# A change to a kernel

A Trainium2 kernel in raw Bass. Each change is traced through the code before it is run; then its result is given, and at the end why.

## The inputs

From the reference program:

~~~python
D_MODEL = 1024
BATCH = 1
SEQ = 256
DEPTH = 1
GRID_W = 64
N_DIFF_HEADS = 4
DIFF_HEAD_DIM = 64
DIFF_V_DIM = 2 * DIFF_HEAD_DIM
ROPE_THETA = 500000.0
ROPE_DIM = DIFF_HEAD_DIM // 4
Q_BLOCK = 128
N_NA_HEADS = 8
NA_HEAD_DIM = 64
NA_KR_MAX = 8
NA_KC = 16
A_QK_W = N_DIFF_HEADS * 2 * DIFF_HEAD_DIM
A_V_W = N_DIFF_HEADS * DIFF_V_DIM
B_W = N_NA_HEADS * NA_HEAD_DIM
IN_W = 2 * A_QK_W + A_V_W + 3 * B_W + 2 * D_MODEL
PEER_HEADS = 8
PEER_N_KEYS = 128
PEER_N_EXPERTS = PEER_N_KEYS * PEER_N_KEYS
PEER_QUERY_DIM = 256
PEER_TOPK = 16
PEER_TOKEN_BLOCK = 128
EPS = 1e-6
kernel_name = "hybrid_diffattn_natten_peer_block"
_drawn_inputs = setup_inputs
def setup_inputs(seed: int = 0) -> dict:
    key = jax.random.key(seed)
    ks = jax.random.split(key, 20)
    f32 = jnp.float32
    nrm = lambda k, shape, scale: jax.random.normal(k, shape, f32) * scale
    return {
        "x": nrm(ks[0], (BATCH, SEQ, D_MODEL), 1.0),
        "w_in": nrm(ks[1], (DEPTH, D_MODEL, IN_W), D_MODEL ** -0.5),
        "w_proj_a": nrm(ks[2], (DEPTH, A_V_W, D_MODEL), A_V_W ** -0.5),
        "w_proj_b": nrm(ks[3], (DEPTH, B_W, D_MODEL), B_W ** -0.5),
        "w_out": nrm(ks[4], (DEPTH, D_MODEL, D_MODEL), D_MODEL ** -0.5),
        "norm_mix": 1.0 + nrm(ks[5], (DEPTH, D_MODEL), 0.02),
        "norm_ffn": 1.0 + nrm(ks[6], (DEPTH, D_MODEL), 0.02),
        "norm_final": 1.0 + nrm(ks[7], (D_MODEL,), 0.02),
        "lambda_q1": nrm(ks[8], (DEPTH, DIFF_HEAD_DIM), 0.1),
        "lambda_k1": nrm(ks[9], (DEPTH, DIFF_HEAD_DIM), 0.1),
        "lambda_q2": nrm(ks[10], (DEPTH, DIFF_HEAD_DIM), 0.1),
        "lambda_k2": nrm(ks[11], (DEPTH, DIFF_HEAD_DIM), 0.1),
        "diff_subln": 1.0 + nrm(ks[12], (DEPTH, DIFF_V_DIM), 0.02),
        "na_rpb": nrm(ks[13], (DEPTH, N_NA_HEADS, 2 * NA_KR_MAX - 1, 2 * NA_KC - 1), 0.1),
        "peer_w_query": nrm(ks[14], (DEPTH, D_MODEL, PEER_HEADS * PEER_QUERY_DIM), D_MODEL ** -0.5),
        "peer_sub_keys": nrm(ks[15], (DEPTH, PEER_HEADS, 2, PEER_N_KEYS, PEER_QUERY_DIM // 2), (PEER_QUERY_DIM // 2) ** -0.5),
        "peer_u": nrm(ks[16], (DEPTH, PEER_N_EXPERTS, D_MODEL), D_MODEL ** -0.5),
        "peer_v": nrm(ks[17], (DEPTH, PEER_N_EXPERTS, D_MODEL), 0.5),
    }
def setup_inputs(seed=0):
    import zlib
    import numpy as np
    out = dict(_drawn_inputs(seed))
    spreads = {}
    factors = {'norm_final': 2.866, 'lambda_k1': 4.413, 'lambda_q2': 4.713}
    for name, (base, spread) in spreads.items():
        noise = np.random.default_rng([zlib.crc32(name.encode()), seed]).standard_normal(out[name].shape)
        drawn = base * np.exp(spread * noise) if base else spread * noise
        out[name] = __import__('jax').numpy.asarray(drawn.astype(out[name].dtype))
    for name, factor in factors.items():
        out[name] = (out[name] * factor).astype(out[name].dtype)
    return out
~~~

## The kernel

This version passes the check below. Parts that the changes do not touch are left out, as marked.

~~~python
from contextlib import ExitStack
import numpy as np
import concourse.bass as bass
from concourse import mybir
F32 = mybir.dt.float32
F32R = mybir.dt.float32r
BF16 = mybir.dt.bfloat16
U32 = mybir.dt.uint32
ALU = mybir.AluOpType
ACT = mybir.ActivationFunctionType
AX_X = mybir.AxisListType.X
P = 128
T = 256
TB = T // P
D = 1024
C = D // P
DH = 64
HA = 4
HB = 8
GRID_W, KC, KR_MAX = 64, 16, 8
ROWS = T // GRID_W
PH, NK, TOPK = 8, 128, 16
HP = PH * 2
EPS = 1e-6
LAM_INIT = 0.8 - 0.6 * float(np.exp(-0.0))
SCALE = DH ** -0.5
SINK = -3.0e38
MASKED = -1.0e30
T_QA, T_KA, T_VA = 0, HA, 2 * HA
T_QB = 3 * HA
T_KB, T_VB = T_QB + 4, T_QB + 8
T_GATE = T_QB + 12
T_PROJ = T_GATE + 16
T_OUT = T_PROJ + C
T_QUERY = T_OUT + C
T_U = T_QUERY + HP
NE_TILES = NK
T_V = T_U + NE_TILES
T_END = T_V + NE_TILES
RAW = 4
RING = 4
# ... lines 42 to 49 stand in the diff
    CONST[_name] = (_at, _at + _n)
    _at += _n
N_CONST = _at
def unit_slot(n):
# ... lines 54 to 59 stand in the diff
    return dve(t), len(same)
def build(nc, stream, vrows, const, cols, keys, bias, lamv, gfin, h1_dram, a_dram, out):
    with ExitStack() as top:
        def psum(name, shape):
            return top.enter_context(nc.psum_tensor(name, shape, F32))
        def sem(name):
            return top.enter_context(nc.semaphore(name))
# ... lines 67 to 74 stand in the diff
            xT = sbs(front, "xT", [P, C, T])
            rstd = sbs(front, "rstd", [P, T])
            with ExitStack() as mixer:
                qkT = sbs(mixer, "qkT", [P, 16, T])
                gates = sbs(mixer, "gates", [P, 16, T])
                vtok = sbs(mixer, "vtok", [P, TB, 8, P])
                biasm = sbs(mixer, "biasm", [P, TB, HB, T])
# ... lines 82 to 94 left out
            with ExitStack() as router:
# ... lines 96 to 109 left out
                eq = sbs(router, "eq", [P, PH * TOPK, TOPK])
# ... lines 111 to 123 stand in the diff
        with ExitStack() as uphase:
            xhi = sbs(uphase, "xhi", [P, C, T], F32R)
            xlo = sbs(uphase, "xlo", [P, C, T], F32R)
            routeT = sbs(uphase, "routeT", [P, 3, T])
# ... lines 128 to 141 stand in the diff
        pO = [psum("pO0", [P, 512]), psum("pO1", [P, 512])]
        pSS = psum("pSS", [P, 2, 512])
        pS = [pSS[:, 0, :], pSS[:, 1, :]]
        pT = [psum("pT0", [P, 512]), psum("pT1", [P, 512])]
# ... lines 146 to 152 stand in the diff
        lo_ready = sem("lo_ready")
        tile_done = sem("tile_done")
        evac_act = sem("evac_act")
        evac_dve = sem("evac_dve")
        dve_order = sem("dve_order")
        act_order = sem("act_order")
        squares = sem("squares")
        ssq_done = sem("ssq_done")
        meansq = sem("meansq")
        root = sem("root")
        normed = sem("normed")
        norm_hi = sem("norm_hi")
        norm_lo = sem("norm_lo")
# ... lines 166 to 170 left out
        bias_masked = sem("bias_masked")
# ... lines 172 to 192 left out
        h1_stored = sem("h1_stored")
        key_scores = sem("key_scores")
        sbank_taken = sem("sbank_taken")
        pick_max = sem("pick_max")
        pick_exp = sem("pick_exp")
# ... lines 198 to 200 left out
        onehot_ready = sem("onehot_ready")
        g_done = sem("g_done")
        gelu_done = sem("gelu_done")
        a_stored = [sem(f"a_stored{s}") for s in range(2)]
        a_landed = [sem(f"a_landed{s}") for s in range(4)]
        final_landed = sem("final_landed")
# ... lines 207 to 214 stand in the diff
        out_stored = sem("out_stored")
        block = top.enter_context(nc.Block())
# ... lines 217 to 239 stand in the diff
                    load(g * RAW + s, s, stream[bass.ds(g * RAW + s, 1)])
            sp.wait_ge(h1_taken, 4)
            sp.dma_start(h1_dram, h1tok[:]).then_inc(h1_stored, 16)
            with sp.Fori(T_U // RAW, T_V // RAW) as g:
                for s in range(RAW):
# ... lines 245 to 277 stand in the diff
                act.wait_ge(raw_landed[s], turn * 16)
                if isinstance(t, int) and t < RING:
# ... lines 280 to 286 stand in the diff
            def norm(k, full, sq):
                act.wait_ge(meansq, k)
                act.activation(rstd[:], rstd[:], ACT.Sqrt).then_inc(root, 1)
# ... lines 290 to 312 stand in the diff
                    act.wait_ge(max_ready, n + 1)
# ... lines 314 to 325 left out
                if k in (T_GATE, T_GATE + 1, T_PROJ - 3, T_PROJ - 2):
                    j = {T_GATE: 0, T_GATE + 1: 1, T_PROJ - 3: 2, T_PROJ - 2: 3}[k]
                    act.wait_ge(y_full, j + 1)
                    half, b = j // 2, j % 2
                    act.activation(yhi[:, half * HA:(half + 1) * HA, b * P:(b + 1) * P], yf[:], ACT.Copy).then_inc(y_hi, 1)
            for k in range(T_PROJ, T_QUERY):
                hi_at(k + LEAD)
                if k < T_OUT:
# ... lines 334 to 349 stand in the diff
                if turns is not None:
                    act.wait_ge(a_stored[s2], turns)
                act.activation(ast[s2][:], pO[s2][:, 0:T], ACT.Gelu).then_inc(evac_act, 1)
            def store(i, s2, count):
                act.wait_ge(evac_act, count)
                act.dma_start(a_dram[bass.ds(i, 1)] if not isinstance(i, int) else a_dram[i], ast[s2][:]).then_inc(a_stored[s2], 16)
            base = evac_engine(T_U - 1)[1]
            for i in range(8):
                hi_at(T_U + i + LEAD)
                n = i
                act.wait_ge(key_scores, n + 1)
                b, q4 = n // 4, n % 4
# ... lines 362 to 391 stand in the diff
                act.activation(ghi[s % 2][:], wfull[s % 2][:], ACT.Copy).then_inc(ghi_ready, 1)
            with act.Fori(0, NE_TILES // 4 - 1) as g:
                for s in range(4):
                    w_hi(g * 4 + s, s)
                    hi(g * 4 + (s + T_V + LEAD), (s + LEAD) % RING, g + (T_V // RAW + (s + LEAD) // RAW + 1))
# ... lines 397 to 404 stand in the diff
            def link(ins):
                order[0] += 1
                ins.then_inc(dve_order, 1)
                dve.wait_ge(dve_order, order[0])
            def norm(k, gain0, full):
                dve.wait_ge(ssq_done, k)
# ... lines 411 to 426 stand in the diff
            dve.wait_ge(lam_exps, 1)
# ... lines 428 to 435 stand in the diff
                dve.wait_ge(probs_turned, n + 1)
# ... lines 437 to 462 left out
            for k in range(T_PROJ + 1):
# ... lines 464 to 467 left out
                    link(dve.tensor_tensor(rtmp[:, 0, :], qkT[:, k, :], K("cos"), ALU.mult))
                    dve.wait_ge(rot_done, k + 1)
                    link(dve.tensor_tensor(rtmp[:, 1, :], pM[k % 2][:, 0:T], K("sin"), ALU.mult))
# ... lines 471 to 485 left out
                for n in units_at(k, 0):
                    dve.wait_ge(scores_done, n + 1)
                    if n < UNITS_A:
                        link(dve.tensor_reduce(mx[:, n, :], pSS[:, :, 0:T], AX_X, ALU.max))
                        dve.tensor_scalar(nmx[:, n, :], mx[:, n, :], -SCALE, None, ALU.mult).then_inc(max_ready, 1)
# ... lines 491 to 497 stand in the diff
                                                 biasm[:, b, 2 * h:2 * h + 2, :], ALU.mult, ALU.add).then_inc(scores_taken, 1)
                        dve.wait_ge(scores_taken, n - UNITS_A + 1)
                        link(dve.tensor_reduce(mx[:, n, :], prob[:, n % 2, :, :], AX_X, ALU.max))
                        dve.tensor_scalar(nmx[:, n, :], mx[:, n, :], -1.0, None, ALU.mult).then_inc(max_ready, 1)
# ... lines 502 to 519 left out
            for k in range(T_PROJ, T_OUT):
# ... lines 521 to 530 left out
                dve.tensor_tensor(mlo[:, j, :], mfull[:, j % 2, :], mhi[:, j, :].bitcast(F32), ALU.subtract).then_inc(m_lo, 1)
                dve.wait_ge(m_lo, j + 1)
            for k in range(T_OUT, T_QUERY):
                j = k - T_OUT
                dve.wait_ge(tile_done, k + 1)
# ... lines 536 to 542 stand in the diff
                dve.tensor_copy(h1tok[:, b, q * 512:(q + 1) * 512], pT[j % 2][:]).then_inc(h1_taken, 1)
            def top16(vals, idx, src, work):
                link(dve.max(vals[:, 0:8], src))
                dve.max_index(idx[:, 0:8], vals[:, 0:8], src)
                link(dve.match_replace(work, vals[:, 0:8], src, SINK))
# ... lines 548 to 583 left out
            def one_hots(k, s):
                def row(a):
                    return routeT[:, a, bass.ds(k * GTOK, GTOK)].unsqueeze(2).to_broadcast([P, GTOK, P])
                io = iota[:].unsqueeze(1).to_broadcast([P, GTOK, P])
                dve.tensor_tensor(onehot[s][:, 1], row(1), io, ALU.is_equal).then_inc(dve_order, 1)
                dve.tensor_tensor(onehot[s][:, 0], row(0), io, ALU.is_equal).then_inc(dve_order, 1)
                dve.wait_ge(dve_order, k * 2 + (order[0] + 2))
# ... lines 591 to 607 stand in the diff
                dve.tensor_tensor(wfull[s % 2][:], aring[s][:], G[:, i, :] if isinstance(i, int) else G[:, bass.ds(i, 1), :], ALU.mult).then_inc(w_ready, 1)
            def low(i, s):
# ... lines 610 to 668 stand in the diff
                    pe.wait_ge(roped, k - 1)
                pe.matmul(pM[k % 2][:, 0:T], K("rot"), qkT[:, k, :], start=True, stop=True).then_inc(rot_done, 1)
# ... lines 671 to 724 left out
            def turn_y(j):
# ... lines 726 to 732 left out
                src = oA if half == 0 else oB
                last = None
# ... lines 735 to 751 stand in the diff
                    scores(n)
# ... lines 753 to 762 left out
            for k in range(T_PROJ, T_OUT):
                tile_wait(k)
                s = k % RING
                for half in range(2):
                    last = split_product(pO[k % 2][:, half * T:(half + 1) * T],
                                         [(whi[s][:, c, :], wlo[s][:, c, :], yhi[:, c, :], ylo[:, c, :]) for c in range(half * HA, (half + 1) * HA)])
                last.then_inc(tile_done, 1)
            pe.wait_ge(m_hi, C)
            pe.wait_ge(m_lo, C)
# ... lines 772 to 778 stand in the diff
                    pe.wait_ge(h1_taken, j - 1)
# ... lines 780 to 790 stand in the diff
            for i in range(8):
                b, q4 = i // 4, i % 4
                if i >= 2:
                    pe.wait_ge(sbank_taken, i - 1)
# ... lines 795 to 801 left out
            def u_tiles(start, stop, with_g):
                with pe.Fori(start // RING, stop // RING) as g:
                    for s in range(RING):
                        i = g * RING + s
                        pe.wait_ge(lo_ready, i + (T_U + 1))
# ... lines 807 to 814 stand in the diff
                            last.then_inc(g_done, 1)
            def turn_route(b):
                pe.wait_ge(routed, b + 1)
# ... lines 818 to 849 stand in the diff
        c[:, CONST[name][0]:CONST[name][1]] = a
    put("ident", np.eye(P, dtype=np.float32))
    put("iota", np.arange(P, dtype=np.float32)[None, :])
    put("ones", 1.0)
    put("iota16", np.arange(16, dtype=np.float32)[None, :])
    rope = DH // 4
    half = rope // 2
    inv = (np.float32(500000.0) ** (-np.arange(0, rope, 2, dtype=np.float32) / np.float32(rope))).astype(np.float32)
    ang = (np.arange(T, dtype=np.float32)[:, None] * inv[None, :]).astype(np.float32)
    rot = np.zeros((P, P), np.float32)
    cos = np.ones((P, T), np.float32)
    sin = np.zeros((P, T), np.float32)
# ... lines 862 to 884 left out
    stream = np.concatenate([tiles(np.asarray(w_in)[0]), tiles(w_proj), tiles(np.asarray(w_out)[0]),
                             tiles(np.asarray(peer_w_query)[0]), tiles(np.asarray(peer_u)[0].T)], axis=0)
    vrows = np.asarray(peer_v)[0].reshape(NE_TILES, P, C, P)
    xT = np.asarray(x)[0].T.reshape(C, P, T).transpose(1, 0, 2)
    cols = np.concatenate([np.asarray(norm_mix)[0].reshape(C, P).T, np.asarray(norm_ffn)[0].reshape(C, P).T,
                           np.asarray(diff_subln)[0].reshape(P, 1)], axis=1)
    keys = np.asarray(peer_sub_keys)[0].reshape(HP, NK, P).transpose(2, 0, 1)
    tok = np.arange(T)
    dr = tok[None, :] // GRID_W - tok[:, None] // GRID_W + KR_MAX - 1
    dc = np.clip(tok[None, :] % GRID_W - tok[:, None] % GRID_W + KC - 1, 0, 2 * KC - 2)
    bias = np.asarray(na_rpb)[0][:, dr, dc].reshape(HB, TB, P, T).transpose(2, 1, 0, 3)
# ... lines 896 to 904 left out
    a_dram = nc.dram_tensor("a_scratch", (NE_TILES, P, T), F32).ap()
# ... lines 906 to 911 left out
~~~

## The check

Each version is built for the chip and then run in the instruction-level simulator with its race detector on. The run must end, and the outputs must be finite and agree with the reference within bounds. A version can fail by a data race, a semaphore race, a deadlock, NaN or inf, wrong values, a read of memory that it has not written, or a refusal by the build. The simulator fills memory that was never written with NaN and refuses most reads of bytes that still belong to an earlier tile. The race detector takes semaphore waits and drains, with what follows from them, as order. Queue order serves between TensorE's matmuls and transposes, except in the row-tile case below; on another engine it does not order a compute instruction's write after an earlier compute instruction's read, whatever the distance. It also counts as data races, when nothing orders them, two engines on one PSUM bank and 32-partition quadrant, reads included; two matmuls from different row tiles of one tiling mode into one bank and quadrant; and two Pool instructions in which different Q7 cores both read or both write the same 16 partitions, the cores being counted from each operand's start partition. A wait on an engine's compute instruction covers its earlier compute instructions. Most reads of SBUF or PSUM bytes last written under another tensor's name are refused, padding included.

## Change 1, to the kernel above

~~~diff
--- before.py
+++ after.py
@@ -42,8 +42,10 @@
 LEAD = 3
 UNITS_A, UNITS_B = 8, 8
 SLOT_A, SLOT_B = T_QB, T_GATE
-U_PLAIN = NE_TILES // 2
-GTOK = T // (NE_TILES - U_PLAIN)
+G_FIRST = 60
+GTOK = 4
+G_STEPS = T // GTOK
+G_END = G_FIRST + G_STEPS
 CONST = {}
 _at = 0
 for _name, _n in (("ident", P), ("iota", P), ("rot", P), ("ones", P), ("cos", T), ("sin", T), ("iota16", 16), ("mask", GRID_W)):
@@ -54,6 +56,12 @@
     return SLOT_A + n if n < UNITS_A else SLOT_B + n - UNITS_A
 def units_at(slot, lag):
     return [n for n in range(UNITS_A + UNITS_B) if unit_slot(n) + lag == slot]
+def token_pair(t):
+    return T_VA <= t < T_QB or T_VB <= t < T_GATE
+def bank_of(t):
+    return (t // 2) % 2 if token_pair(t) else t % 2
+def last_use(t):
+    return max((x for x in range(t) if bank_of(x) == bank_of(t)), default=None)
 def evac_engine(t):
     dve = lambda x: x < T_VA or T_PROJ <= x < T_QUERY
     same = [x for x in range(t + 1) if dve(x) == dve(t)]
@@ -67,8 +75,10 @@
         def sbs(stack, name, shape, dt=F32):
             return stack.enter_context(nc.sbuf_tensor(name, shape, dt))
         raw = [sbs(top, f"raw{s}", [P, C, P]) for s in range(RAW)]
-        whi = [sbs(top, f"whi{s}", [P, C, P], F32R) for s in range(RING)]
-        wlo = [sbs(top, f"wlo{s}", [P, C, P], F32R) for s in range(RING)]
+        whis = sbs(top, "whis", [P, RING, C, P], F32R)
+        wlos = sbs(top, "wlos", [P, RING, C, P], F32R)
+        whi = [whis[:, s] for s in range(RING)]
+        wlo = [wlos[:, s] for s in range(RING)]
         with ExitStack() as front:
             cst = sbs(front, "cst", [P, N_CONST])
             col = sbs(front, "col", [P, 2 * C + 1])
@@ -111,13 +121,14 @@
                 route = sbs(router, "route", [P, TB, 3, PH, TOPK])
                 gsum = sbs(router, "gsum", [P, 2, PH])
                 h1tok = sbs(router, "h1tok", [P, TB, D])
-            small = sbs(front, "small", [P, 1])
+            ones = sbs(front, "ones", [P, P])
         G = sbs(top, "G", [P, NK, T])
         mx = sbs(top, "mx", [P, 16, 2])
         nmx = sbs(top, "nmx", [P, 16, 2])
         zs = sbs(top, "zs", [P, 16, 2])
         rz = sbs(top, "rz", [P, 16, 2])
         lam = sbs(top, "lam", [P, 8])
+        fin = sbs(top, "fin", [P, 8])
         ssA = sbs(top, "ssA", [P, 2, TB * HA])
         ident = sbs(top, "ident", [P, P])
         iota = sbs(top, "iota", [P, P])
@@ -128,14 +139,14 @@
             onehot = [sbs(uphase, f"onehot{s}", [P, 2, GTOK, P]) for s in range(2)]
             ast = [sbs(uphase, f"ast{s}", [P, T]) for s in range(2)]
         with ExitStack() as vphase:
+            htok = sbs(vphase, "htok", [P, TB, D])
+            gf = sbs(vphase, "gf", [P, D])
+            fsq = sbs(vphase, "fsq", [P, D])
+            glo = [sbs(vphase, f"glo{s}", [P, T], F32R) for s in range(2)]
+            vpad = sbs(vphase, "vpad", [P, T])
             aring = [sbs(vphase, f"aring{s}", [P, T]) for s in range(4)]
             wfull = [sbs(vphase, f"wfull{s}", [P, T]) for s in range(2)]
             ghi = [sbs(vphase, f"ghi{s}", [P, T], F32R) for s in range(2)]
-            glo = [sbs(vphase, f"glo{s}", [P, T], F32R) for s in range(2)]
-            zero = sbs(vphase, "zero", [P, 512], BF16)
-            gf = sbs(vphase, "gf", [P, D])
-            htok = sbs(vphase, "htok", [P, TB, D])
-            fin = sbs(vphase, "fin", [P, 8])
         def K(name):
             a, b = CONST[name]
             return cst[:, a:b]
@@ -146,7 +157,11 @@
         pM = [psum("pM0", [P, 512]), psum("pM1", [P, 512])]
         acc = [[pT[0], pT[1]], [pM[0], pM[1]]]
         raw_landed = [sem(f"raw_landed{s}") for s in range(RAW)]
+        x_landed = [sem("x_landed0"), sem("x_landed1")]
+        gains_landed = sem("gains_landed")
         const_landed = sem("const_landed")
+        ones_ready = sem("ones_ready")
+        squares_dve = sem("squares_dve")
         bias_landed = sem("bias_landed")
         keys_landed = sem("keys_landed")
         hi_ready = sem("hi_ready")
@@ -207,8 +222,10 @@
         w_ready = sem("w_ready")
         ghi_ready = sem("ghi_ready")
         glo_ready = sem("glo_ready")
-        zeroed = sem("zeroed")
+        vlo_ready = sem("vlo_ready")
         acc_done = sem("acc_done")
+        h2_ready = sem("h2_ready")
+        fin_sum = sem("fin_sum")
         fin_ms = sem("fin_ms")
         fin_root = sem("fin_root")
         out_ready = sem("out_ready")
@@ -217,23 +234,28 @@
         ngroups = (T_V - RAW) // RAW
         @block.sync
         def _(sp):
-            sp.dma_start(xT[:], const["xT"]).then_inc(const_landed, 16)
+            half = C // 2
+            for q in range(2):
+                sp.dma_start(xT[:, q * half:(q + 1) * half, :], const["xT"][:, q * half:(q + 1) * half, :]).then_inc(x_landed[q], 16)
+            sp.dma_start(raw[0][:], stream[0]).then_inc(raw_landed[0], 16)
+            sp.dma_start(col[:], cols).then_inc(gains_landed, 16)
+            for t in range(1, RAW):
+                sp.dma_start(raw[t][:], stream[t]).then_inc(raw_landed[t], 16)
             sp.dma_start(cst[:], const["cst"]).then_inc(const_landed, 16)
-            sp.dma_start(ident[:], const["cst"][:, 0:P]).then_inc(const_landed, 16)
-            sp.dma_start(iota[:], const["cst"][:, P:2 * P]).then_inc(const_landed, 16)
-            sp.dma_start(col[:], cols).then_inc(const_landed, 16)
+            sp.dma_start(ident[:], const["cst"][:, CONST["ident"][0]:CONST["ident"][1]]).then_inc(const_landed, 16)
+            sp.dma_start(iota[:], const["cst"][:, CONST["iota"][0]:CONST["iota"][1]]).then_inc(const_landed, 16)
             for s in range(4):
                 sp.dma_start(rtmp[:, s // 2, (s % 2) * DH:(s % 2 + 1) * DH], lamv[s:s + 1, :].to_broadcast([P, DH])).then_inc(const_landed, 16)
-            for t in range(RAW):
-                sp.dma_start(raw[t][:], stream[t]).then_inc(raw_landed[t], 16)
-            sp.dma_start(biasm[:], bias).then_inc(bias_landed, 16)
             def load(t, s, row):
                 sp.wait_ge(lo_ready, t - RAW + 1)
                 sp.dma_start(raw[s][:], row).then_inc(raw_landed[s], 16)
-            with sp.Fori(1, T_QUERY // RAW + 1) as g:
+            for t in range(RAW, 2 * RAW):
+                load(t, t % RAW, stream[t])
+            sp.dma_start(biasm[:], bias).then_inc(bias_landed, 16)
+            with sp.Fori(2, T_QUERY // RAW + 1) as g:
                 for s in range(RAW):
                     load(g * RAW + s, s, stream[bass.ds(g * RAW + s, 1)])
-            sp.wait_ge(norm_lo, 2)
+            sp.wait_ge(norm_lo, 2 * C)
             sp.dma_start(keysT[:], keys).then_inc(keys_landed, 16)
             with sp.Fori(T_QUERY // RAW + 1, T_U // RAW) as g:
                 for s in range(RAW):
@@ -245,33 +267,49 @@
                     load(g * RAW + s, s, stream[bass.ds(g * RAW + s, 1)])
             for s in range(RAW):
                 load(T_V + s, s, vrows[s:s + 1])
+            def load_v(i, s):
+                sp.wait_ge(vlo_ready, i - RAW + 1)
+                load(i + T_V, s, vrows[bass.ds(i, 1)] if not isinstance(i, int) else vrows[i])
+                sp.wait_ge(w_ready, i - 3)
+                sp.wait_ge(a_stored[s % 2], 16 * (NE_TILES // 2))
+                sp.dma_start(aring[s][:], a_dram[bass.ds(i, 1)] if not isinstance(i, int) else a_dram[i]).then_inc(a_landed[s], 16)
+            for s in range(RAW):
+                load_v(RAW + s, s)
             sp.wait_ge(tile_done, T_V)
-            sp.wait_ge(g_done, NE_TILES - U_PLAIN)
             sp.wait_ge(h1_stored, 16)
-            for s in range(2):
-                sp.wait_ge(a_stored[s], 16 * (NE_TILES // 2))
-            for s in range(4):
-                sp.dma_start(aring[s][:], a_dram[s]).then_inc(a_landed[s], 16)
             sp.dma_start(gf[:], gfin.to_broadcast([P, D])).then_inc(final_landed, 16)
             sp.dma_start(htok[:], h1_dram).then_inc(final_landed, 16)
-            with sp.Fori(1, NE_TILES // RAW) as g:
+            with sp.Fori(2, NE_TILES // RAW) as g:
                 for s in range(RAW):
-                    load(g * RAW + s + T_V, s, vrows[bass.ds(g * RAW + s, 1)])
-                    sp.wait_ge(w_ready, g * RAW + s - 3)
-                    sp.dma_start(aring[s][:], a_dram[bass.ds(g * RAW + s, 1)]).then_inc(a_landed[s], 16)
-            sp.wait_ge(out_ready, TB)
-            sp.dma_start(out, htok[:]).then_inc(out_stored, 16)
-            sp.wait_ge(out_stored, 16)
+                    load_v(g * RAW + s, s)
+            for b in range(TB):
+                sp.wait_ge(out_ready, b + 1)
+                sp.dma_start(out[:, b, :], htok[:, b, :]).then_inc(out_stored, 16)
+            sp.wait_ge(out_stored, 16 * TB)
         @block.gpsimd
         def _(pool):
+            pool.memset(ones[:], 1.0).then_inc(ones_ready, 1)
+            def low(t, s):
+                pool.wait_ge(hi_ready, t + 1)
+                pool.tensor_tensor(wlo[s], raw[s][:], whi[s].bitcast(F32), ALU.subtract).then_inc(lo_ready, 1)
+            for t in range(2 * RING):
+                low(t, t % RING)
             pool.wait_ge(bias_landed, 16)
-            pool.wait_ge(const_landed, 16 * 9)
-            bview = biasm[:].rearrange("p b h (r c) -> p (b h r) c", c=GRID_W)
-            pool.tensor_tensor(bview, bview, K("mask").unsqueeze(1).to_broadcast([P, TB * HB * ROWS, GRID_W]), ALU.add).then_inc(bias_masked, 1)
-            with pool.Fori(0, T_END // RING) as g:
+            pool.wait_ge(const_landed, 16 * 7)
+            bview = biasm[:].rearrange("p b h (r c) -> p b (h r) c", c=GRID_W)
+            mask = K("mask").unsqueeze(1).to_broadcast([P, HB, GRID_W])
+            for part in range(TB * ROWS):
+                view = bview[:, part // ROWS, (part % ROWS) * HB:(part % ROWS + 1) * HB, :]
+                pool.tensor_tensor(view, view, mask, ALU.add).then_inc(bias_masked, 1)
+                low(2 * RING + part, part % RING)
+            with pool.Fori(4, T_V // RING) as g:
+                for s in range(RING):
+                    low(g * RING + s, s)
+            with pool.Fori(T_V // RING, T_END // RING) as g:
                 for s in range(RING):
                     pool.wait_ge(hi_ready, g * RING + s + 1)
-                    pool.tensor_tensor(wlo[s][:], raw[s][:], whi[s][:].bitcast(F32), ALU.subtract).then_inc(lo_ready, 1)
+                    pool.tensor_tensor(wlo[s][:, 0:C // 2, :], raw[s][:, 0:C // 2, :], whi[s][:, 0:C // 2, :].bitcast(F32),
+                                       ALU.subtract).then_inc(lo_ready, 1)
         @block.scalar
         def _(act):
             def hi(t, s, turn):
@@ -280,7 +318,7 @@
                     pass
                 else:
                     act.wait_ge(tile_done, t - RING + 1)
-                act.activation(whi[s][:], raw[s][:], ACT.Copy).then_inc(hi_ready, 1)
+                act.activation(whi[s], raw[s][:], ACT.Copy).then_inc(hi_ready, 1)
             def hi_at(t):
                 if t < T_END:
                     hi(t, t % RING, t // RAW + 1)
@@ -290,23 +328,28 @@
                 for c in range(C):
                     act.wait_ge(normed, C * (k - 1) + c + 1)
                     act.activation(xhi[:, c, :], full[:, c, :], ACT.Copy).then_inc(norm_hi, 1)
-            act.wait_ge(const_landed, 16 * 9)
-            act.activation(gates[:, 0:C, :], xT[:], ACT.Square).then_inc(squares, 1)
-            for t in range(LEAD):
-                hi_at(t)
+            act.preload_act_table(ACT.Sqrt)
+            act.wait_ge(x_landed[0], 16)
+            act.activation(gates[:, 0:C // 2, :], xT[:, 0:C // 2, :], ACT.Square).then_inc(squares, 1)
+            hi_at(0)
+            hi_at(1)
+            norm(1, qkT, gates)
+            hi_at(2)
             act.wait_ge(lam_sums, 1)
             act.activation(lam[:, 2:4], lam[:, 0:2], ACT.Exp).then_inc(lam_exps, 1)
-            norm(1, qkT, gates)
             for k in range(T_PROJ):
                 hi_at(k + LEAD)
-                if k >= T_VA:
+                if token_pair(k):
+                    if k % 2:
+                        act.wait_ge(tile_done, k + 1)
+                        v = k - 1 - T_VA if k < T_QB else k - 1 - T_VB + HA
+                        act.activation(vtok[:, :, v:v + 2, :], pO[bank_of(k)][:].rearrange("p (b v n) -> p b v n", b=TB, v=2),
+                                       ACT.Copy).then_inc(evac_act, 2)
+                elif k >= T_VA:
                     act.wait_ge(tile_done, k + 1)
-                    src = pO[k % 2][:, 0:T]
+                    src = pO[bank_of(k)][:, 0:T]
                     if k >= T_GATE:
                         act.activation(gates[:, k - T_GATE, :], src, ACT.Tanh, scale=0.5).then_inc(evac_act, 1)
-                    elif T_VA <= k < T_QB or T_VB <= k:
-                        v = k - T_VA if k < T_QB else k - T_VB + HA
-                        act.activation(vtok[:, :, v, :], src.rearrange("p (b n) -> p b n", b=TB), ACT.Copy).then_inc(evac_act, 1)
                     else:
                         act.activation(qkT[:, k - T_QB + 8, :], src, ACT.Copy).then_inc(evac_act, 1)
                 for n in units_at(k, 0):
@@ -334,16 +377,18 @@
                     j = k - T_PROJ
                     act.wait_ge(m_full, j + 1)
                     act.activation(mhi[:, j, :], mfull[:, j % 2, :], ACT.Copy).then_inc(m_hi, 1)
-            for c in range(C):
-                act.wait_ge(evac_dve, evac_engine(T_OUT + c)[1])
-                act.activation(gates[:, c, :], xT[:, c, :], ACT.Square).then_inc(squares, 1)
+                elif k == T_OUT:
+                    act.preload_act_table(ACT.Sqrt)
+                if k > T_OUT:
+                    act.wait_ge(evac_dve, evac_engine(k - 1)[1])
+                    act.activation(gates[:, k - 1 - T_OUT, :], xT[:, k - 1 - T_OUT, :], ACT.Square).then_inc(squares, 1)
+            act.wait_ge(evac_dve, evac_engine(T_QUERY - 1)[1])
+            act.activation(gates[:, C - 1, :], xT[:, C - 1, :], ACT.Square).then_inc(squares, 1)
             norm(2, qkT, gates)
             for k in range(T_QUERY, T_U):
                 hi_at(k + LEAD)
                 act.wait_ge(tile_done, k + 1)
                 act.activation(qp[:, k - T_QUERY, :], pO[k % 2][:, 0:T], ACT.Copy).then_inc(evac_act, 1)
-                if k >= T_QUERY + 4 and (k - T_QUERY) % 2 == 1:
-                    pass
             act.preload_act_table(ACT.Gelu)
             def gelu(t, i, s2, turns):
                 act.wait_ge(tile_done, t + 1)
@@ -362,30 +407,35 @@
                 act.activation(sc[:, b, q4 * 4:(q4 + 1) * 4, :], pS[n % 2].rearrange("p (h k) -> p h k", h=4), ACT.Copy).then_inc(sbank_taken, 1)
                 gelu(T_U + i, i, i % 2, None if i < 2 else 16 * (i // 2))
                 store(i, i % 2, base + i + 1)
-            place_exp = {20: 0, 40: 1}
-            i0 = 8
-            for stop in (20, 40, U_PLAIN):
+            def u_step(g, s):
+                i = g * 4 + s
+                hi(i + (T_U + LEAD), (s + LEAD) % RING, g + (T_U // RAW + (s + LEAD) // RAW + 1))
+                gelu(i + T_U, i, s % 2, (g * 2 + s // 2) * 16)
+                store(i, s % 2, i + (base + 1))
+                return i
+            for b, (i0, stop) in enumerate(((8, 20), (20, 40))):
                 with act.Fori(i0 // 4, stop // 4) as g:
                     for s in range(4):
-                        i = g * 4 + s
-                        hi(i + (T_U + LEAD), (s + LEAD) % RING, g + (T_U // RAW + (s + LEAD) // RAW + 1))
-                        gelu(i + T_U, i, s % 2, (g * 2 + s // 2) * 16)
-                        store(i, s % 2, i + (base + 1))
-                if stop in place_exp:
-                    b = place_exp[stop]
-                    act.wait_ge(pick_max, b + 1)
-                    act.activation(route[:, b, 2, :, :], route[:, b, 2, :, :], ACT.Exp).then_inc(pick_exp, 1)
-                    act.preload_act_table(ACT.Gelu)
-                i0 = stop
-            with act.Fori(U_PLAIN // 4, NE_TILES // 4) as g:
+                        u_step(g, s)
+                act.wait_ge(pick_max, b + 1)
+                act.activation(route[:, b, 2, :, :], route[:, b, 2, :, :], ACT.Exp).then_inc(pick_exp, 1)
+                act.preload_act_table(ACT.Gelu)
+            with act.Fori(40 // 4, G_FIRST // 4) as g:
                 for s in range(4):
-                    i = g * 4 + s
-                    hi(i + (T_U + LEAD), (s + LEAD) % RING, g + (T_U // RAW + (s + LEAD) // RAW + 1))
-                    gelu(i + T_U, i, s % 2, (g * 2 + s // 2) * 16)
-                    store(i, s % 2, i + (base + 1))
-                    act.wait_ge(g_done, i - U_PLAIN + 1)
-                    act.activation(G[:, :, bass.ds((i - U_PLAIN) * GTOK, GTOK)].rearrange("p i t -> p t i"),
+                    u_step(g, s)
+            with act.Fori(G_FIRST // 4, G_END // 4) as g:
+                for s in range(4):
+                    i = u_step(g, s)
+                    act.wait_ge(g_done, i - G_FIRST + 1)
+                    act.activation(G[:, :, bass.ds((i - G_FIRST) * GTOK, GTOK)].rearrange("p i t -> p t i"),
                                    pS[s % 2].rearrange("p (t i) -> p t i", t=GTOK), ACT.Copy).then_inc(sbank_taken, 1)
+            for s in range(4):
+                act.wait_ge(a_stored[s % 2], 16 * (s // 2 + 1))
+                act.dma_start(aring[s][:], a_dram[s]).then_inc(a_landed[s], 16)
+            with act.Fori(G_END // 4, NE_TILES // 4) as g:
+                for s in range(4):
+                    u_step(g, s)
+            act.preload_act_table(ACT.Sqrt)
             def w_hi(i, s):
                 act.wait_ge(w_ready, i + 1)
                 act.wait_ge(tile_done, i + (T_V - 1))
@@ -397,8 +447,14 @@
             for i in range(NE_TILES - 4, NE_TILES):
                 w_hi(i, i)
                 hi_at(T_V + i + LEAD)
-            act.wait_ge(fin_ms, 1)
-            act.activation(fin[:, 2:4], fin[:, 0:2], ACT.Sqrt).then_inc(fin_root, 1)
+            for b in range(TB):
+                act.wait_ge(h2_ready, 2 * (b + 1))
+                if b:
+                    act.wait_ge(fin_sum, b)
+                act.activation(fsq[:], htok[:, b, :], ACT.Square, accum_out=fin[:, b:b + 1]).then_inc(fin_sum, 1)
+            for b in range(TB):
+                act.wait_ge(fin_ms, b + 1)
+                act.activation(fin[:, 4 + b:5 + b], fin[:, 2 + b:3 + b], ACT.Sqrt).then_inc(fin_root, 1)
         @block.vector
         def _(dve):
             order = [0]
@@ -411,16 +467,21 @@
                 dve.tensor_scalar(rstd[:], pM[0][:, 0:T], 1.0 / D, EPS, ALU.mult, ALU.add).then_inc(meansq, 1)
                 dve.wait_ge(root, k)
                 link(dve.reciprocal(rstd[:], rstd[:]))
-                for c in range(C):
-                    dve.scalar_tensor_tensor(full[:, c, :], xT[:, c, :], col[:, gain0 + c:gain0 + c + 1], rstd[:],
-                                             ALU.mult, ALU.mult).then_inc(normed, 1)
-                dve.wait_ge(normed, C * k)
-                for c in range(C):
-                    dve.wait_ge(norm_hi, C * (k - 1) + c + 1)
-                    ins = dve.tensor_tensor(xlo[:, c, :], full[:, c, :], xhi[:, c, :].bitcast(F32), ALU.subtract)
-                    if c == C - 1:
-                        ins.then_inc(norm_lo, 1)
-            dve.wait_ge(const_landed, 16 * 9)
+                for c in range(C + 1):
+                    if c < C:
+                        dve.scalar_tensor_tensor(full[:, c, :], xT[:, c, :], col[:, gain0 + c:gain0 + c + 1], rstd[:],
+                                                 ALU.mult, ALU.mult).then_inc(normed, 1)
+                    if c >= 1:
+                        done = C * (k - 1) + c
+                        dve.wait_ge(normed, done)
+                        dve.wait_ge(norm_hi, done)
+                        dve.tensor_tensor(xlo[:, c - 1, :], full[:, c - 1, :], xhi[:, c - 1, :].bitcast(F32), ALU.subtract).then_inc(norm_lo, 1)
+            dve.wait_ge(x_landed[1], 16)
+            dve.tensor_tensor(gates[:, C // 2:C, :], xT[:, C // 2:C, :], xT[:, C // 2:C, :], ALU.mult).then_inc(squares_dve, 1)
+            dve.wait_ge(x_landed[0], 16)
+            dve.wait_ge(gains_landed, 16)
+            norm(1, 0, qkT)
+            dve.wait_ge(const_landed, 16 * 7)
             for m in range(2):
                 link(dve.tensor_tensor(mtmp[:, m, 0:DH], rtmp[:, m, 0:DH], rtmp[:, m, DH:2 * DH], ALU.mult))
             dve.tensor_reduce(lam[:, 0:2], mtmp[:, :, 0:DH], AX_X, ALU.add).then_inc(lam_sums, 1)
@@ -428,8 +489,7 @@
             link(dve.tensor_tensor(lam[:, 4:5], lam[:, 3:4], lam[:, 2:3], ALU.subtract))
             link(dve.tensor_scalar(lam[:, 5:6], lam[:, 4:5], -LAM_INIT, None, ALU.add))
             link(dve.tensor_scalar(lam[:, 6:7], col[:, 2 * C:2 * C + 1], 1.0 - LAM_INIT, None, ALU.mult))
-            norm(1, 0, qkT)
-            dve.wait_ge(norm_lo, 1)
+            dve.wait_ge(norm_lo, C)
             def take_turned(n):
                 if n >= 2:
                     dve.wait_ge(pv_done, n - 1)
@@ -491,7 +551,7 @@
                     else:
                         h, b = (n - UNITS_A) % HA, (n - UNITS_A) // HA
                         if n == UNITS_A:
-                            dve.wait_ge(bias_masked, 1)
+                            dve.wait_ge(bias_masked, TB * ROWS)
                         if n - 2 >= UNITS_A:
                             dve.wait_ge(probs_turned, n - 1)
                         dve.scalar_tensor_tensor(prob[:, n % 2, :, :], pSS[:, :, 0:T], SCALE,
@@ -536,7 +596,7 @@
                 dve.scalar_tensor_tensor(xT[:, j, :], pO[k % 2][:, 0:T], 0.5, xT[:, j, :], ALU.mult, ALU.add).then_inc(evac_dve, 1)
             dve.wait_ge(evac_dve, evac_engine(T_QUERY - 1)[1])
             norm(2, C, qkT)
-            dve.wait_ge(norm_lo, 2)
+            dve.wait_ge(norm_lo, 2 * C)
             for j in range(4):
                 dve.wait_ge(h1_turned, j + 1)
                 b, q = j // 2, j % 2
@@ -591,17 +651,13 @@
                 dve.tensor_tensor(onehot[s][:, 1], onehot[s][:, 1], row(2), ALU.mult).then_inc(onehot_ready, 1)
             one_hots(0, 0)
             one_hots(1, 1)
-            n_steps = NE_TILES - U_PLAIN
+            n_steps = G_STEPS
             with dve.Fori(1, n_steps // 2) as g:
                 for s in range(2):
                     dve.wait_ge(g_done, g * 2 + s - 1)
                     one_hots(g * 2 + s, s)
             order[0] += 2 * n_steps
             dve.wait_ge(g_done, n_steps)
-            dve.wait_ge(tile_done, T_V)
-            for s in range(2):
-                dve.wait_ge(a_stored[s], 16 * (NE_TILES // 2))
-            dve.memset(zero[:], 0.0).then_inc(zeroed, 1)
             dve.wait_ge(sbank_taken, 8 + n_steps)
             def weights(i, s, turn):
                 dve.wait_ge(a_landed[s], turn * 16)
@@ -610,59 +666,70 @@
                 dve.wait_ge(w_ready, i + 1)
                 dve.wait_ge(ghi_ready, i + 1)
                 dve.tensor_tensor(glo[s % 2][:], wfull[s % 2][:], ghi[s % 2][:].bitcast(F32), ALU.subtract).then_inc(glo_ready, 1)
+            def v_low(i, s):
+                dve.wait_ge(hi_ready, i + (T_V + 1))
+                dve.tensor_tensor(wlo[s][:, C // 2:C, :], raw[s][:, C // 2:C, :], whi[s][:, C // 2:C, :].bitcast(F32),
+                                  ALU.subtract).then_inc(vlo_ready, 1)
             weights(0, 0, 1)
             weights(1, 1, 1)
+            for i in range(LEAD):
+                v_low(i, i)
             with dve.Fori(0, NE_TILES // 4 - 1) as g:
                 for s in range(4):
                     low(g * 4 + s, s)
                     dve.wait_ge(glo_ready, g * 4 + s + 1)
                     weights(g * 4 + s + 2, (s + 2) % 4, g + ((s + 2) // 4 + 1))
+                    v_low(g * 4 + s + LEAD, (s + LEAD) % RING)
             for i in range(NE_TILES - 4, NE_TILES):
                 low(i, i)
                 dve.wait_ge(glo_ready, i + 1)
                 if i + 2 < NE_TILES:
                     weights(i + 2, (i + 2) % 4, (i + 2) // 4 + 1)
+                if i + LEAD < NE_TILES:
+                    v_low(i + LEAD, (i + LEAD) % RING)
             dve.wait_ge(final_landed, 32)
-            dve.wait_ge(acc_done, 1)
             for b in range(TB):
+                dve.wait_ge(acc_done, b + 1)
                 for q in range(2):
-                    link(dve.tensor_tensor(htok[:, b, q * 512:(q + 1) * 512], acc[b][q][:], htok[:, b, q * 512:(q + 1) * 512], ALU.add))
+                    part = htok[:, b, q * 512:(q + 1) * 512]
+                    dve.tensor_tensor(part, acc[b][q][:], part, ALU.add).then_inc(h2_ready, 1)
             for b in range(TB):
-                sq = G[:, 0:4, :].rearrange("p a b -> p (a b)")
-                link(dve.tensor_tensor(sq, htok[:, b], htok[:, b], ALU.mult))
-                link(dve.tensor_reduce(fin[:, 4 + b:5 + b], sq, AX_X, ALU.add))
-            dve.tensor_scalar(fin[:, 0:2], fin[:, 4:6], 1.0 / D, EPS, ALU.mult, ALU.add).then_inc(fin_ms, 1)
-            dve.wait_ge(fin_root, 1)
-            link(dve.reciprocal(fin[:, 6:8], fin[:, 2:4]))
+                dve.wait_ge(fin_sum, b + 1)
+                dve.tensor_scalar(fin[:, 2 + b:3 + b], fin[:, b:b + 1], 1.0 / D, EPS, ALU.mult, ALU.add).then_inc(fin_ms, 1)
+            dve.wait_ge(h2_ready, 2 * TB)
             for b in range(TB):
+                dve.wait_ge(fin_root, b + 1)
+                link(dve.reciprocal(fin[:, 6 + b:7 + b], fin[:, 4 + b:5 + b]))
                 dve.scalar_tensor_tensor(htok[:, b], htok[:, b], fin[:, 6 + b:7 + b], gf[:], ALU.mult, ALU.mult).then_inc(out_ready, 1)
         @block.tensor
         def _(pe):
-            def split_product(dst, terms):
+            def split_product(dst, terms, norm_base=None):
                 last = None
                 for c, (sh, sl, mh, ml) in enumerate(terms):
+                    if norm_base is not None:
+                        pe.wait_ge(norm_lo, norm_base + c + 1)
                     for q, (st, mv) in enumerate(((sh, mh), (sh, ml), (sl, mh))):
                         last = pe.matmul(dst, st, mv, start=(c == 0 and q == 0), stop=(c == len(terms) - 1 and q == 2))
                 return last
             def tile_wait(t):
                 pe.wait_ge(lo_ready, t + 1)
-                if t >= 2:
-                    by_dve, count = evac_engine(t - 2)
+                if last_use(t) is not None:
+                    by_dve, count = evac_engine(last_use(t))
                     pe.wait_ge(evac_dve if by_dve else evac_act, count)
-            def tile(s, bank, mh, ml):
-                return split_product(pO[bank][:, 0:T], [(whi[s][:, c, :], wlo[s][:, c, :], mh[:, c, :], ml[:, c, :]) for c in range(C)])
-            def token_tile(s, bank):
+            def tile(s, bank, mh, ml, norm_base=None):
+                return split_product(pO[bank][:, 0:T], [(whi[s][:, c, :], wlo[s][:, c, :], mh[:, c, :], ml[:, c, :]) for c in range(C)], norm_base)
+            def token_tiles(s, bank):
                 last = None
                 for b in range(TB):
                     tok = slice(b * P, (b + 1) * P)
-                    last = split_product(pO[bank][:, tok], [(xhi[:, c, tok], xlo[:, c, tok], whi[s][:, c, :], wlo[s][:, c, :]) for c in range(C)])
+                    last = split_product(pO[bank][:, b * 2 * P:(b + 1) * 2 * P],
+                                         [(xhi[:, c, tok], xlo[:, c, tok], whis[:, s:s + 2, c, :], wlos[:, s:s + 2, c, :]) for c in range(C)])
                 return last
-            def sum_of_squares(k):
-                last = None
-                for c in range(C):
-                    pe.wait_ge(squares, 1 if k == 1 else 1 + c + 1)
-                    last = pe.matmul(pM[0][:, 0:T], K("ones"), gates[:, c, :], start=c == 0, stop=c == C - 1)
-                last.then_inc(ssq_done, 1)
+            def square_sum(c, sem, count):
+                pe.wait_ge(sem, count)
+                ins = pe.matmul(pM[0][:, 0:T], ones[:], gates[:, c, :], start=c == 0, stop=c == C - 1)
+                if c == C - 1:
+                    ins.then_inc(ssq_done, 1)
             def rotate(k):
                 pe.wait_ge(evac_dve, k + 1)
                 if k >= 2:
@@ -735,17 +802,21 @@
                 for h in range(HA):
                     last = pe.transpose(pT[j % 2][:, h * P:(h + 1) * P], src[:, b, h, :], ident[:])
                 last.then_inc(y_turned, 1)
-            pe.wait_ge(const_landed, 16 * 9)
-            sum_of_squares(1)
-            pe.wait_ge(norm_lo, 1)
-            pe.wait_ge(norm_hi, C)
+            pe.wait_ge(ones_ready, 1)
+            for c in range(C):
+                square_sum(c, squares if c < C // 2 else squares_dve, 1)
             for k in range(T_PROJ):
-                tile_wait(k)
-                if T_VA <= k < T_QB or T_VB <= k < T_GATE:
-                    last = token_tile(k % RING, k % 2)
+                if token_pair(k):
+                    if k % 2 == 0:
+                        tile_wait(k)
+                    else:
+                        pe.wait_ge(lo_ready, k + 1)
+                        token_tiles(k % RING - 1, bank_of(k)).then_inc(tile_done, 2)
                 else:
-                    last = tile(k % RING, k % 2, xhi, xlo)
-                last.then_inc(tile_done, 1)
+                    tile_wait(k)
+                    tile(k % RING, bank_of(k), xhi, xlo, 0 if k == 0 else None).then_inc(tile_done, 1)
+                if k == 0:
+                    pe.wait_ge(const_landed, 16 * 7)
                 if 1 <= k <= T_VA:
                     rotate(k - 1)
                 for n in units_at(k, 0):
@@ -772,7 +843,10 @@
             for k in range(T_OUT, T_QUERY):
                 tile_wait(k)
                 tile(k % RING, k % 2, mhi, mlo).then_inc(tile_done, 1)
-            sum_of_squares(2)
+                if k >= T_OUT + 2:
+                    square_sum(k - T_OUT - 2, squares, 1 + k - T_OUT - 1)
+            for c in (C - 2, C - 1):
+                square_sum(c, squares, 1 + c + 1)
             for j in range(4):
                 b, q = j // 2, j % 2
                 if j >= 2:
@@ -780,11 +854,9 @@
                 for c in range(4):
                     last = pe.transpose(pT[j % 2][:, c * P:(c + 1) * P], xT[:, q * 4 + c, b * P:(b + 1) * P], ident[:])
                 last.then_inc(h1_turned, 1)
-            pe.wait_ge(norm_hi, 2 * C)
-            pe.wait_ge(norm_lo, 2)
             for k in range(T_QUERY, T_U):
                 tile_wait(k)
-                tile(k % RING, k % 2, xhi, xlo).then_inc(tile_done, 1)
+                tile(k % RING, k % 2, xhi, xlo, C if k == T_QUERY else None).then_inc(tile_done, 1)
             pe.wait_ge(keys_landed, 16)
             pe.wait_ge(evac_act, evac_engine(T_U - 1)[1])
             n = 0
@@ -807,8 +879,8 @@
                         pe.wait_ge(evac_act, i + (base - 1))
                         tile(s, s % 2, xhi, xlo).then_inc(tile_done, 1)
                         if with_g:
-                            pe.wait_ge(onehot_ready, i - U_PLAIN + 1)
-                            pe.wait_ge(sbank_taken, i - U_PLAIN + 7)
+                            pe.wait_ge(onehot_ready, i - G_FIRST + 1)
+                            pe.wait_ge(sbank_taken, i - G_FIRST + 7)
                             for tok in range(GTOK):
                                 last = pe.matmul(pS[s % 2][:, tok * P:(tok + 1) * P], onehot[s % 2][:, 1, tok, :], onehot[s % 2][:, 0, tok, :],
                                                  start=True, stop=True)
@@ -818,32 +890,36 @@
                 for a in range(3):
                     last = pe.transpose(pM[b][:, a * P:(a + 1) * P], route[:, b, a].rearrange("p h k -> p (h k)"), ident[:])
                 last.then_inc(route_turned, 1)
-            u_tiles(8, U_PLAIN, False)
+            u_tiles(8, G_FIRST, False)
             turn_route(0)
             turn_route(1)
-            u_tiles(U_PLAIN, NE_TILES, True)
-            pe.wait_ge(zeroed, 1)
+            u_tiles(G_FIRST, G_END, True)
+            u_tiles(G_END, NE_TILES, False)
             pe.wait_ge(route_taken, 2)
             pe.wait_ge(h1_taken, 4)
-            for b in range(TB):
-                for q in range(2):
-                    pe.matmul(acc[b][q][:], zero[:, 0:P], zero[:], start=True, stop=False)
-            with pe.Fori(0, NE_TILES // RING) as g:
+            def v_tile(i, s, first=False, final=False):
+                pe.wait_ge(lo_ready, i + (T_V + 1))
+                pe.wait_ge(vlo_ready, i + 1)
+                pe.wait_ge(glo_ready, i + 1)
+                vh = whi[s].rearrange("p c n -> p (c n)")
+                vl = wlo[s].rearrange("p c n -> p (c n)")
+                last = None
+                for b in range(TB):
+                    wh, wl = ghi[s % 2][:, b * P:(b + 1) * P], glo[s % 2][:, b * P:(b + 1) * P]
+                    for n, (st, mv) in enumerate(((wh, vh), (wh, vl), (wl, vh))):
+                        for q in range(2):
+                            last = pe.matmul(acc[b][q][:], st, mv[:, q * 512:(q + 1) * 512], start=first and n == 0, stop=final and n == 2)
+                    if final:
+                        last.then_inc(acc_done, 1)
+                if not final:
+                    last.then_inc(tile_done, 1)
+            for s in range(RING):
+                v_tile(s, s, first=s == 0)
+            with pe.Fori(1, NE_TILES // RING - 1) as g:
                 for s in range(RING):
-                    pe.wait_ge(lo_ready, g * RING + (s + T_V + 1))
-                    pe.wait_ge(glo_ready, g * RING + s + 1)
-                    vh = whi[s][:].rearrange("p c n -> p (c n)")
-                    vl = wlo[s][:].rearrange("p c n -> p (c n)")
-                    for b in range(TB):
-                        wh, wl = ghi[s % 2][:, b * P:(b + 1) * P], glo[s % 2][:, b * P:(b + 1) * P]
-                        for st, mv in ((wh, vh), (wh, vl), (wl, vh)):
-                            for q in range(2):
-                                last = pe.matmul(acc[b][q][:], st, mv[:, q * 512:(q + 1) * 512], start=False, stop=False)
-                    last.then_inc(tile_done, 1)
-            for b in range(TB):
-                for q in range(2):
-                    last = pe.matmul(acc[b][q][:], zero[:, 0:P], zero[:], start=False, stop=True)
-            last.then_inc(acc_done, 1)
+                    v_tile(g * RING + s, s)
+            for s in range(RING):
+                v_tile(NE_TILES - RING + s, s, final=s == RING - 1)
 def constants():
     c = np.zeros((P, N_CONST), np.float32)
     def put(name, a):
~~~

### Trace

1. Hunks in order.
 - Constants: `G_FIRST`=60, `GTOK`=4, `G_STEPS`=64, `G_END`=124; new `bank_of` and `last_use`.
 - SBUF: `whis`/`wlos` replace eight tensors; `small` becomes `ones` [P,128] in `front`; `fin` moves to `top`; the `vphase` order changes.
 - Semaphores: `x_landed`, `gains_landed`, `ones_ready`, `squares_dve`, `vlo_ready`, `h2_ready` and `fin_sum` appear; `zeroed` goes.
 - sync: split loads, `const_landed` of 7, `load_v`, output in two halves.
 - Pool: `memset(ones)`, mask in eight parts interleaved with `low`, half `wlo` in the V phase.
 - ACT: split squares, paired V evacuation, `aring` loads, final squares.
 - DVE: split squares, interleaved norm, `v_low`, new tail.
 - PE: `token_tiles`, `square_sum` with `ones`, `u_tiles` in three ranges, accumulators without the zero matmul.

2. Do the weight views hold? `whis[:, s]` keeps [P, C, P]. For tokens, `whis[:, s:s + 2, c, :]` is 2x128 = 256 moving columns, against `pO[bank][:, b*2*P:(b+1)*2*P]`, 256 columns; two b fill 512, one bank. At k=9, `k % RING - 1` is 0; at 11 it is 2. The evacuation's `(b v n)` matches that layout.

3. Does pairing deadlock? At k=8 PE only waits as far as the tile goes, then runs `rotate(7)`: `last_use(8)` is 6. At k=9 it needs `lo_ready` 10, so `hi(9)`, which ACT issues at step 6 after `tile_done` 6. At step 9 ACT's `hi(12)` wants `tile_done` 9; the pair raises it from 8 to 10. It is satisfied without a circular wait. `evac_act` rises by 2, so `evac_engine(9)`'s count is met at the pair. For k=12, `last_use` is 9 in bank 0, covered.

4. Is `const_landed` 7 exact? `cst`, `ident`, `iota` and four `lamv` pieces make 7; `col` moved to `gains_landed`, which DVE waits before `norm`. PE reads `K("rot")` only after its wait at k=0. The `gates` halves come from ACT (`squares`) and DVE (`squares_dve`), and PE waits on each. Closed.

5. Pool: tiles 0..7, then parts 0..7 with tiles 8..15, then `Fori(4, ...)` begins at 16. `part // ROWS` gives b 0,1 and `(part % ROWS) * HB` steps 8 over the 32 rows of (h r). DVE waits `bias_masked` 8. The bias load follows loads 4..7, which need `lo_ready` 1..4, made before Pool waits for the bias. No cycle.

6. Who owns the bytes of `ones`? It is created by `ones = sbs(front, "ones", [P, P])` after `with ExitStack() as mixer:` and `with ExitStack() as router:` have both closed, at `front`'s level. A closed context's space is given back. The kernel depends on such reuse: `keysT` is loaded only after `norm_lo` completes, since the `mixer` tensors are then dead, and the 128 KiB `G` is made after `front` closes. The question is where `ones` falls: right after the persistent `front` tensors, the last printed being `rstd`. That is also where `mixer` begins, with `qkT` as its first tensor. So `ones`, 512 bytes per partition, covers `qkT[:, 0, 0:128]`.

7. Is that harmless in the first norm? `pool.memset(ones[:], 1.0)` increments `ones_ready`, PE waits it and runs eight `square_sum` matmuls, and the last increments `ssq_done`. DVE waits `ssq_done`, ACT roots, and only then does DVE write `full[:, 0, :]`, which is `qkT[:, 0, :]`. Every read of `ones` precedes that write, with waits between. The first use reads the right values.

8. Is `ones` still intact for the second norm? After step 7 DVE writes `qkT[:, 0, :]` with x times gain times `rstd`, and later mixer code uses that row for the first QA tile. No further `memset` of `ones` exists; Pool's stream holds only subtractions and mask adds afterwards. At k = `T_OUT + 2`, PE runs `square_sum(0, squares, 2)`, with `ones[:]` as stationary operand. Those bytes were last written under the name `qkT`. The removed form read `K("ones")` from `cst`, a tensor alive throughout `front`, made before `mixer`; the old `small` had no printed reader. So this read is refused; were it permitted, `ssq_done` 2 would carry a sum weighted by stale values.

9. Could a left-out line place `ones` elsewhere? Lines 82 to 94 and 96 to 109 could hold other tensors, but a tensor put at `front` level after `mixer` would share bytes with `mixer` too; only more than 16 KiB of such space would carry `ones` past `qkT`, and into `gates` or beyond. Nothing printed suggests that. The verdict rests on the printed order.

10. V-phase aliasing, briefly. `htok` 8 KiB, `gf` 4, `fsq` 4, `glo` 2 and `vpad` 1 make 19 KiB, equal to `xhi` 8, `xlo` 8 and `routeT` 3. So `aring` begins at `onehot[0]`, 4 KiB, and `wfull`/`ghi` lie on `onehot[1]`. ACT loads `aring` after waiting `g_done` 64, when the one-hots are dead. `glo` falls on `routeT`, whose last DVE read precedes. `htok` and `gf`, over `xhi`/`xlo`, wait `tile_done` `T_V`.

11. Accumulators: `start=first and n == 0` for tile 0 sets each of four banks once per b,q; later matmuls add. The final tile increments `acc_done` per b and DVE waits b+1 before reading that b's banks; PE writes the other b in other banks. `wlo` halves come from Pool and DVE, each awaited by `v_tile`. `aring` refills wait `w_ready` i-3, slot reuse by four. No fault.

12. Weighing: the paired tiles, the mask and the V phase close. The certain fault is the second sum of squares reading `ones` over bytes that `qkT` has overwritten, on every schedule and before the router phase. Its write and read are ordered by semaphores, so no race precedes it. The forecast is a refused read of another tensor's data.

Verdict before the run: it reads memory that it has not written, or goes out of bounds (chance of passing: 9 in 100).

### Result

The version read memory that it had not written, or went out of bounds.

~~~text
RuntimeError: Attempt to read data for sbuf tensor ones (id: 51) accessed memory that's potentially conflicting with
  - qkT (line 76, 
~~~

## Trying a fix

Step 8 found this fault, on the placement in step 6: the refused read of `ones` (id 51) conflicts with `qkT`, and 76 is the line in the entry of `qkT`. Keeping `ones` for the first sum and giving the second `K("ones")`, alive throughout `front`, moves no tensor.

~~~diff
--- before.py
+++ after.py
@@ -726,7 +726,7 @@
                                          [(xhi[:, c, tok], xlo[:, c, tok], whis[:, s:s + 2, c, :], wlos[:, s:s + 2, c, :]) for c in range(C)])
                 return last
-            def square_sum(c, sem, count):
+            def square_sum(c, sem, count, weight=K("ones")):
                 pe.wait_ge(sem, count)
-                ins = pe.matmul(pM[0][:, 0:T], ones[:], gates[:, c, :], start=c == 0, stop=c == C - 1)
+                ins = pe.matmul(pM[0][:, 0:T], weight, gates[:, c, :], start=c == 0, stop=c == C - 1)
                 if c == C - 1:
                     ins.then_inc(ssq_done, 1)
@@ -805,5 +805,5 @@
             pe.wait_ge(ones_ready, 1)
             for c in range(C):
-                square_sum(c, squares if c < C // 2 else squares_dve, 1)
+                square_sum(c, squares if c < C // 2 else squares_dve, 1, ones[:])
             for k in range(T_PROJ):
                 if token_pair(k):
~~~

The first sum reads `ones` before DVE writes `qkT`, with `ssq_done` between them. The second reads `cst`, which still holds the value 1.0 there and which PE has awaited through `const_landed` at k=0. No address or count moves, so no space is added. The remaining risk is a later fault that the refusal hid, in the interleaved use of `pM[0]` or in the V phase; the printed waits there appear to close. Chance of passing: 83 in 100.

The patched version passed the check.

The run confirms that the second sum was the refused read: the first still reads `ones[:]` and passes. The patch cures the fault, since the second sum now reads true ones; the patched version was not run on a chip. It gives up only the use of `ones` in the second sum; the early first sum stays. Declaring `ones` before `mixer` opens would be another place, at 512 bytes more per partition beneath `mixer` and `router`.

## Why change 1 failed

The rule that decides the case, that most reads of bytes last written under another tensor's name are refused, a matmul's stationary operand here, is the checker's, stated under "The check". A chip would be harmed too (not run): the code shows the second norm summing squares weighted by `qkT` values. Before the change both sums read `K("ones")` from `cst`, which is allocated before `mixer` and lives all through `front`, and `small` had no printed reader.

The trace in hindsight. The forecast of the trace was right. Step 8 decided it, with step 6 placing `ones` on `qkT[:, 0, 0:128]` (16 x 256 x 4 bytes is 16 KiB of `qkT`, 128 x 4 bytes is 512 of `ones`) and step 7 clearing the first norm. Step 9 rested on left-out allocations, and said so; the message, by naming `qkT`, settles that the two overlap.

To carry over. When a change adds a tensor after nested allocation contexts have closed, compare its whole life, from first write to last read, with the writes to the tensors that used that space, and test the second use as well as the first.
